# A change to a kernel

A Trainium2 kernel in raw Bass. Each change is traced through the code before it is run; then its result is given, and at the end why.

## The inputs

From the reference program:

~~~python
D_MODEL = 1024
BATCH = 1
SEQ = 1024
DEPTH = 1
ATTN_HEADS = 4
ATTN_QK_DIM = 64
ATTN_V_DIM = 2 * ATTN_QK_DIM
ATTN_WIDTH = ATTN_HEADS * ATTN_V_DIM
QK_COLS = ATTN_HEADS * ATTN_QK_DIM
Q_BLOCK = 128
CONV_WIDTH = D_MODEL // 4
CONV_KERNEL = 31
SSM_WIDTH = D_MODEL // 4
SSM_GROUP = 16
SSM_GROUPS = SSM_WIDTH // SSM_GROUP
SSM_STATE = 64
MIX_WIDTH = ATTN_WIDTH + CONV_WIDTH + SSM_WIDTH
IN_COLS = 4 * QK_COLS + ATTN_WIDTH + 2 * CONV_WIDTH + SSM_WIDTH
REL_BUCKETS = 32
REL_MAX_EXACT = REL_BUCKETS // 2
REL_MAX_DIST = 128
N_EXPERT_GROUPS = 4
EXPERTS_PER_GROUP = 8
N_EXPERTS = N_EXPERT_GROUPS * EXPERTS_PER_GROUP
TOP_K_IN_GROUP = 2
EXPERT_FF = D_MODEL // 2
MOE_BLOCK = 256
RMS_EPS = 1e-6
LN_EPS = 1e-5
kernel_name = "hymba_diffattn_conformer_s5_hmoe"
~~~

The reference program's inputs, by name, type and shape:

~~~text
x: float32 [1, 1024, 1024]
rel_bias: float32 [32, 4]
ln1_g: float32 [1, 1024]
w_in: float32 [1, 1024, 2304]
lam_q1: float32 [1, 64]
lam_k1: float32 [1, 64]
lam_q2: float32 [1, 64]
lam_k2: float32 [1, 64]
subln_g: float32 [1, 128]
conv_w: float32 [1, 31, 256]
conv_b: float32 [1, 256]
conv_ln_g: float32 [1, 256]
conv_ln_b: float32 [1, 256]
ssm_lam_re: float32 [1, 16, 64]
ssm_lam_im: float32 [1, 16, 64]
ssm_log_dt: float32 [1, 16]
ssm_b_re: float32 [1, 16, 64, 16]
ssm_b_im: float32 [1, 16, 64, 16]
ssm_c_re: float32 [1, 16, 16, 64]
ssm_c_im: float32 [1, 16, 16, 64]
ssm_d: float32 [1, 256]
ssm_glu_w: float32 [1, 256, 256]
ssm_glu_b: float32 [1, 256]
w_out: float32 [1, 1024, 1024]
ln2_g: float32 [1, 1024]
group_router_w: float32 [1, 1024, 4]
group_router_b: float32 [1, 4]
expert_router_w: float32 [1, 1024, 32]
expert_router_b: float32 [1, 32]
w_gate: float32 [1, 32, 1024, 512]
w_up: float32 [1, 32, 1024, 512]
w_down: float32 [1, 32, 512, 1024]
final_g: float32 [1024]
~~~

## The kernel

This version passes the check below. Parts that the changes do not touch are left out, as marked.

~~~python
import math
from contextlib import ExitStack
import numpy as np
import concourse.bass as bass
import concourse.mybir as mybir
from concourse.mybir import ActivationFunctionType as ACT
from concourse.mybir import AluOpType as ALU
from concourse.mybir import AxisListType as AX
F32 = mybir.dt.float32
BF16 = mybir.dt.bfloat16
I32 = mybir.dt.int32
U32 = mybir.dt.uint32
P = 128
D = 1024
L = 1024
KD = D // P
NT = L // P
HEADS, DK, DV = 4, 64, 128
CH = 256
TAPS = 31
GROUPS, GCH, STATES = 16, 16, 64
PAIRS = GROUPS // 2
CHUNK = 8
NC = L // CHUNK
SCAN_STEPS = int(math.log2(NC))
WCH = 256
BUCKETS = 32
EXPERTS, EGROUPS, EPG, FF = 32, 4, 8, 512
FK = FF // P
HALF = P // 2
MAXBLK = EXPERTS + 2 * L // HALF
EXTRA = MAXBLK - EXPERTS
AHEAD = 4
NBLK = MAXBLK + AHEAD
SLOTS = 3
SLOT = 3 * KD * FF
RMS_EPS, LN_EPS = 1e-6, 1e-5
SCALE = DK ** -0.5
LAM_INIT = 0.8 - 0.6 * math.exp(0.0)
NEG = -1e30
TWO_PI = (6.28125, 0.0019350051879882812, 3.019915981956753e-07)
ROUND = 12582912.0
PI = 3.1415925
CHUNKS = [(1024, "v"), (2048, "ssm"), (1280, "v"), (1792, "gate"), (1536, "a"),
          (0, "qk"), (128, "qk"), (512, "qk"), (640, "qk")]
def units():
    out = []
    for c, (_, kind) in enumerate(CHUNKS):
        if kind in ("ssm", "v"):
            out += [(c, kind, i) for i in range(NT)]
        else:
            out += [(c, kind, i) for i in range(4)]
    return out
UNITS = units()
LAST_UNIT = {c: max(n for n, u in enumerate(UNITS) if u[0] == c) for c in range(len(CHUNKS))}
EARLY_UNITS = len(UNITS) - 2
MISC = ([("conv_to_tok", i) for i in range(4)] + [("ssm_to_ch", i) for i in range(4)]
        + [("conv_to_ch", i) for i in range(4)] + [("glu", i) for i in range(4)] + [("head", i) for i in range(NT)])
FIRST_HEAD = MISC.index(("head", 0))
NI = HEADS * NT
ITERS = 4 * (NT - 1) + 18
def parts(k):
    return 1 if k // HEADS < 4 else 2
def parts_before(k):
    return sum(parts(j) for j in range(k))
def tile_at(k, off):
    t, r = divmod(k - off, HEADS)
    return t if r == 0 and 0 <= t < NT else None
def unit_bank(u):
    return 4 + u % 4 if u < EARLY_UNITS - 2 else 6 if u == EARLY_UNITS - 2 else 7
def misc_bank(n):
    return 4 + n % 2 if n < 12 else 5
def build(nc, t):
    with ExitStack() as ctx:
        def sb(name, shape, dt=F32):
            return ctx.enter_context(nc.sbuf_tensor(name, shape, dt))
        def sem(name):
            return ctx.enter_context(nc.semaphore(name))
        sums = nc.dram_tensor("sum_rows", [2, L, D], F32, kind="Internal").ap()
        x2_dram = sums[0]
        band_rows = nc.dram_tensor("band_rows", [HEADS, P, 384], F32, kind="Internal").ap()
        toep_rows = nc.dram_tensor("toep_rows", [GROUPS, GCH, 2 * P], F32, kind="Internal").ap()
        h2_dram = nc.dram_tensor("h2_rows", [L, D], F32, kind="Internal").ap()
        h2_half = h2_dram.rearrange("n (h d) -> (n h) d", h=2)
        y2_half = sums.rearrange("r n (h d) -> (r n h) d", h=2)
        RD = sb("RD", [P, 8192])
        band = sb("band", [P, HEADS, 256])
        xr = sb("xr", [P, 1024])
        W = sb("W", [P, 40960])
        RA = W[:, 0:8192]
        RB = W[:, 8192:16384]
        RE = W[:, 16384:20480]
        RC = W[:, 20480:24576]
        RF = W[:, 24576:32768]
        RG = W[:, 32768:40960]
# ... lines 96 to 110 left out
        UT = RG[:, 2048:4096].rearrange("p (g c) -> p g c", g=GROUPS)
        XR = RG[:, 4096:5120].rearrange("p (a c) -> p a c", a=PAIRS)
        XI = RG[:, 5120:6144].rearrange("p (a c) -> p a c", a=PAIRS)
# ... lines 114 to 120 left out
        TG = RE[:, 2048:4096].rearrange("p (g n) -> p g n", g=GROUPS)
        CAR = RD[:, 0:1152].rearrange("p (a t h) -> p a t h", a=PAIRS, t=9)
        CAI = RD[:, 1152:2304].rearrange("p (a t h) -> p a t h", a=PAIRS, t=9)
        VBR = RD[:, 6144:7168].rearrange("p (a i h) -> p a i h", a=PAIRS, i=CHUNK)
        VBI = RD[:, 7168:8192].rearrange("p (a i h) -> p a i h", a=PAIRS, i=CHUNK)
        s0 = 2304
        def scratch(n):
            nonlocal s0
            s0 += n
            assert s0 <= 4096
            return RD[:, s0 - n:s0]
# ... lines 132 to 134 left out
        BBR = scratch(128).rearrange("p (a h) -> p a h", a=PAIRS)
        BBI = scratch(128).rearrange("p (a h) -> p a h", a=PAIRS)
        PWR = scratch(72).rearrange("p (t a) -> p t a", a=PAIRS)
        PWI = scratch(72).rearrange("p (t a) -> p t a", a=PAIRS)
        RVR = scratch(64).rearrange("p (t a) -> p t a", a=PAIRS)
        RVI = scratch(64).rearrange("p (t a) -> p t a", a=PAIRS)
# ... lines 141 to 153 left out
        actT = RD[:, 2560:2816]
        actb = RD[:, 2816:3072]
        yb = [RD[:, 3072:3584], RD[:, 3584:4096]]
        ylast = RD[:, 4096:4608]
        ends = RD[:, 5376:5376 + EXPERTS].bitcast(I32)
        counts_i = RD[:, 5664:5671].bitcast(I32)
        cur = RD[:, 5680:5681].bitcast(U32)
        pdump = RD[:, 5690:5690 + 2 + AHEAD]
        stab = RD[:, 5408:5408 + (1 + SLOTS) * MAXBLK].bitcast(I32).rearrange("p (n b) -> p n b", n=1 + SLOTS)
        down1 = RD[:, 6144:8192].rearrange("p (k n) -> p k n", k=FK)
        upgate1 = W[:, 3 * SLOT:3 * SLOT + KD * FF].rearrange("p (k g n) -> p k g n", k=KD, g=2)
        x3 = W[:, 2 * SLOT:2 * SLOT + NT * D].rearrange("p (t n) -> p t n", t=NT)
        y0 = W[:, 0:NT * D].rearrange("p (t n) -> p t n", t=NT)
        def slot_up(s):
            return W[:, s * SLOT:s * SLOT + KD * FF].rearrange("p (h k n) -> p h k n", h=2, k=KD // 2)
        def slot_gate(s):
            return W[:, s * SLOT + KD * FF:s * SLOT + 2 * KD * FF].rearrange("p (h k n) -> p h k n", h=2, k=KD // 2)
        def slot_down(s):
            return W[:, s * SLOT + 2 * KD * FF:(s + 1) * SLOT].rearrange("p (h k n) -> p h k n", h=2, k=FK // 2)
        r0 = 0
        def route(n):
            nonlocal r0
            r0 += n
            assert r0 <= 8192
            return RD[:, r0 - n:r0]
# ... lines 179 to 182 left out
        MM = route(512).rearrange("p (r n) -> p r n", r=16)
        MP = route(512).rearrange("p (r n) -> p r n", r=16)
        RK = route(256).rearrange("p (t n) -> p t n", t=NT)
# ... lines 186 to 194 left out
        def rrv(name, n=None):
            return RR[name]
# ... lines 197 to 218 left out
        PDR = sb("PDR", [P, SCAN_STEPS, PAIRS])
        PDI = sb("PDI", [P, SCAN_STEPS, PAIRS])
        mhalf = sb("mhalf", [P, NT])
# ... lines 222 to 227 left out
        ms3 = sb("ms3", [P, NT])
        ms3v = sb("ms3v", [P, NT])
        rstd3 = sb("rstd3", [P, NT])
# ... lines 231 to 239 left out
        iotai = RG[:, 0:128].bitcast(I32)
        iotaf = sb("iotaf", [P, P])
        padrow = sb("padrow", [P, 1])
        toki = RG[:, 128:136].bitcast(I32)
        tokf = sb("tokf", [P, NT])
        tabi = sb("tabi", [P, 2, NBLK], U32)
        tabg = xr[:, 0:NBLK]
        psum = ctx.enter_context(nc.psum_tensor("psum", [P, 8, 512], F32))
        def bank(i):
            return psum[:, i, :]
        def banks(i, n):
            return psum[:, i:i + n, :].rearrange("p b n -> p (b n)")
# ... lines 252 to 348 left out
        cur_c = sem("cur_c")
# ... lines 350 to 359 left out
        ex_ye = sem("ex_ye")
        x2_out = [sem(f"x2_out{i}") for i in range(3)]
        tail_y = sem("tail_y")
        zero_ok = sem("zero_ok")
        zero_out = sem("zero_out")
        scat_out = [sem(f"scat_out{i}") for i in range(2)]
        moe_done = sem("moe_done")
        fg_in = sem("fg_in")
        y_in = [sem(f"y_in{i}") for i in range(NT)]
        x3_ok = sem("x3_ok")
        ms3_ok = sem("ms3_ok")
        ms3v_ok = sem("ms3v_ok")
        rstd3_ok = sem("rstd3_ok")
        fin_ok = sem("fin_ok")
        fin_out = sem("fin_out")
        g2x = g2e[:, :].rearrange("p (h c) -> p c h", h=2).unsqueeze(3)
        fgb = band[:, :, :].rearrange("p h n -> p (h n)")
        def bc(ap, shape):
            return ap.to_broadcast(shape)
        def vec(name, **kw):
            return t[name].rearrange("o (k p) -> (o p) k", **kw)
# ... lines 381 to 412 left out
        SET_N = len(set_loads)
        PAR_N = len(par_loads)
        block = ctx.enter_context(nc.Block())
        @block.sync
        def _(sp):
            def load_chunk(c):
                base, kind = CHUNKS[c]
                if c >= 3:
                    sp.wait_ge(unit_ps, LAST_UNIT[c - 3] + 1)
                rows = t["w_in"][0].rearrange("(k p) n -> p k n", p=P)
                if kind != "qk":
                    sp.dma_start(win[:, c % 3], rows[:, :, base:base + WCH]).then_inc(win_in[c % 3], 16)
                    return
                for q in range(4):
                    col = base + CH * (q % 2) + DK * (q // 2)
                    sp.dma_start(win[:, c % 3, :, DK * q:DK * q + DK], rows[:, :, col:col + DK]).then_inc(win_in[c % 3], 16)
            for i in range(NT):
                sp.dma_start(xt[:, i, :], t["x"][0, i * P:(i + 1) * P, :]).then_inc(x_in[i], 16)
                if i in (1, 3, 5):
                    load_chunk(i // 2)
            sp.wait_ge(zero_ok, 1)
            sp.dma_start(sums[1].rearrange("(t p) n -> p t n", p=P), bc(RE[:, 0:1024].unsqueeze(1), [P, NT, D])).then_inc(zero_out, 16)
            sp.wait_ge(band_row, 1)
            sp.dma_start(band_rows, bc(brow[:, :].unsqueeze(1), [HEADS, P, 384])).then_inc(band_dram, 16)
            sp.wait_ge(band_dram, 16)
            sp.dma_start(band[:, :, :], bass.AP(tensor=band_rows.tensor, offset=P - 1,
                                                ap=[[383, P], [384 * P, HEADS], [1, 256]])).then_inc(band_in, 16)
            sp.wait_ge(k_ev, 1)
            sp.wait_ge(kz_ok, 1)
# ... lines 442 to 454 left out
            def expert(p):
                return EPG * (p % EGROUPS) + p // EGROUPS
            def load_up(p):
                sp.dma_start(slot_up(p % SLOTS), t["w_up"][0, expert(p)].rearrange("(h p k) n -> p h k n", h=2, p=P)).then_inc(wug_in[p % SLOTS], 16)
            def load_gate(p):
                sp.dma_start(slot_gate(p % SLOTS), t["w_gate"][0, expert(p)].rearrange("(h p k) n -> p h k n", h=2, p=P)).then_inc(wug_in[p % SLOTS], 16)
            def load_down(p):
                sp.dma_start(slot_down(p % SLOTS), t["w_down"][0, expert(p)].rearrange("(h p k) n -> p h k n", h=2, p=P)).then_inc(wd_in[p % SLOTS], 16)
            def load_x(i):
                sp.dma_start(xa[:, i % 2, :], t["x"][0, i * P:(i + 1) * P, :]).then_inc(xa_in[i % 2], 16)
# ... lines 465 to 474 left out
            for i in range(NT):
                sp.wait_ge(x2_ok, 2 * i + 2)
                sp.dma_start(x2_dram[i * P:(i + 1) * P, :], x2[:, i % 3, :]).then_inc(x2_out[i % 3], 16)
                if i + 2 < NT:
                    load_x(i + 2)
# ... lines 480 to 482 left out
                if i == 5:
# ... lines 484 to 487 left out
                    load_down(1)
                    sp.dma_start(fgb, t["final_g"].rearrange("(o d) -> o d", o=1).to_broadcast([P, D])).then_inc(fg_in, 16)
            load_up(2)
            load_gate(2)
# ... lines 492 to 495 left out
            def last_of(p):
                return sp.value_load(ends[0:1, p:p + 1], min_val=1, max_val=MAXBLK)
# ... lines 498 to 504 left out
                if p > SLOTS:
                    sp.wait_ge(ex_y, gone[p - 1])
                    load_down(p - 1)
            sp.wait_ge(moe_done, 2 + AHEAD)
            for i in range(NT):
                sp.dma_start(x3[:, i, :], sums[0, i * P:(i + 1) * P, :]).then_inc(y_in[i], 16)
                sp.dma_start(y0[:, i, :], sums[1, i * P:(i + 1) * P, :]).then_inc(y_in[i], 16)
            for i in range(NT):
                sp.wait_ge(fin_ok, i + 1)
                sp.dma_start(t["out"][0, i * P:(i + 1) * P, :], x3[:, i, :]).then_inc(fin_out, 16)
            sp.wait_ge(fin_out, 16 * NT)
        @block.gpsimd
        def _(pool):
            n = [0]
            def link(ins):
                n[0] += 1
                ins.then_inc(pool_c, 1)
                pool.wait_ge(pool_c, n[0])
            link(pool.memset(ident[:, :], 0.0))
            pool.affine_select(out=ident[:, :], in_=ident[:, :], compare_op=ALU.not_equal, fill=1.0, base=0,
                               pattern=[[-1, P]], channel_multiplier=1).then_inc(const_ok, 1)
            pool.memset(mhalf[:, :], -0.5).then_inc(const_ok, 1)
            for r in range(4):
                pool.wait_ge(msv_ok, r + 1)
                if r == 0:
                    pool.wait_ge(const_ok, 2)
                pool.tensor_tensor(rstd[:, 2 * r:2 * r + 2], msv[:, 2 * r:2 * r + 2], mhalf[:, 0:2], ALU.pow)\
                    .then_inc(rstd_ok, 1)
            pool.memset(RE[:, 0:1024], 0.0).then_inc(zero_ok, 1)
            pool.memset(ksb[:, :, 0:P], 0.0).then_inc(kz_ok, 1)
            link(pool.memset(onesb[:, :], 1.0))
            link(pool.memset(tri[:, :], 1.0))
# ... lines 537 to 549 left out
            pool.wait_ge(uT_ps, 4)
            pool.tensor_tensor(uc, uc, bc(dbc.rearrange("p (g h) -> p g h", h=GCH).unsqueeze(2), [P, GROUPS, CHUNK, GCH]), ALU.mult).then_inc(ud_ok, 1)
            pool.wait_ge(vin_ev, 4)
            pool.wait_ge(toep_dram, 64)
# ... lines 554 to 573 left out
            pool.wait_ge(ln_var, 1)
            pool.tensor_tensor(lnr[:, :], lnv[:, :], mhalf[:, :], ALU.pow).then_inc(ln_rstd, 1)
            def head_scale(i):
                pool.wait_ge(head_var, i + 1)
                pool.tensor_tensor(hrstd[:, :, i], hssv[:, :, i], mhalf[:, 0:HEADS], ALU.pow).then_inc(head_rstd, 1)
                pool.wait_ge(head_rstd, i + 1)
                o = mixT[:, 0:HEADS, i * P:(i + 1) * P]
                pool.tensor_tensor(o, o, bc(hrstd[:, :, i].unsqueeze(2), [P, HEADS, DV]), ALU.mult).then_inc(head_o, 1)
            for k in range(ITERS):
                i = tile_at(k, 7)
# ... lines 584 to 586 left out
                if i is not None:
                    pool.wait_ge(ms2v_ok, i + 1)
                    pool.tensor_tensor(rstd2[:, i:i + 1], ms2v[:, i:i + 1], mhalf[:, 0:1], ALU.pow).then_inc(rstd2_ok, 1)
            pool.wait_ge(tab_ps, 1)
            pool.wait_ge(h2_out, 16 * NT)
            def gather(b):
                pool.indirect_dma_start(xg[b % AHEAD], None, h2_half,
                                        bass.IndirectOffsetOnAxis(ap=tabi[:, 0, b:b + 1], axis=0),
                                        bounds_check=2 * L - 1, oob_is_err=False).then_inc(gather_in[b % AHEAD], 16)
            def scatter(rows, y, done):
                pool.indirect_dma_start(y2_half, bass.IndirectOffsetOnAxis(ap=rows, axis=0), y, None,
                                        bounds_check=4 * L - 1, oob_is_err=False, compute_op=ALU.add).then_inc(done, 16)
            def block_io(b):
                pool.wait_ge(ex_xT, b + 1)
                gather(b + AHEAD)
                if b:
                    pool.wait_ge(ex_ye, b)
                    scatter(tabi[:, 1, b - 1:b], yb[(b - 1) % 2], scat_out[(b - 1) % 2])
            pool.wait_ge(idx_ok, 1)
            for b in range(AHEAD):
                gather(b)
            pool.wait_ge(zero_out, 16)
            for s in range(3):
                pool.wait_ge(x2_out[s], 16 * ((NT - 1 - s) // 3 + 1))
            for b in range(EXPERTS):
                block_io(b)
            more = pool.value_load(counts_i[0:1, 0:1], min_val=0, max_val=EXTRA)
            def extra(k):
                if k < EXTRA:
                    with pool.If(more > k):
                        block_io(EXPERTS + k)
                        extra(k + 1)
                        pool.nop()
            extra(0)
            pool.tensor_copy(cur[:, 0:1], tabi[:, 1, bass.ds(more + (EXPERTS - 1), 1)]).then_inc(cur_c, 1)
            pool.wait_ge(tail_y, 1)
            pool.wait_ge(cur_c, 1)
            scatter(cur[:, 0:1], ylast, scat_out[0])
            got = [pool.value_load(counts_i[0:1, 1 + n:2 + n], min_val=16, max_val=16 * MAXBLK) for n in range(AHEAD + 2)]
            for n, done in enumerate(gather_in + scat_out):
                pool.wait_ge(done, got[n])
                pool.tensor_tensor(pdump[:, n:n + 1], mhalf[:, 0:1], mhalf[:, 0:1], ALU.add).then_inc(moe_done, 1)
            for i in range(NT):
                pool.wait_ge(ms3v_ok, i + 1)
                pool.tensor_tensor(rstd3[:, i:i + 1], ms3v[:, i:i + 1], mhalf[:, 0:1], ALU.pow).then_inc(rstd3_ok, 1)
        @block.scalar
        def _(act):
            n = [0]
            def link(ins):
                n[0] += 1
                ins.then_inc(act_c, 1)
                act.wait_ge(act_c, n[0])
# ... lines 639 to 684 left out
            for i in range(4):
                act.wait_ge(uT_ps, i + 1)
                act.activation(UT[:, 4 * i:4 * i + 4, :].rearrange("p g c -> p (g c)"), bank(i), ACT.Copy).then_inc(uT_ev, 1)
            act.wait_ge(zero_out, 16)
            for i in range(4):
                act.wait_ge(wi_ps, i + 1)
                dst = (WinR, WinI)[i // 2]
# ... lines 692 to 746 left out
            def exps(k, m):
                nk = (k // HEADS + 1) * P
                far = max(nk - 256, 0)
                p = p1[k % 3] if m == 0 else p2[k % 2]
                st_ = smx[:, k % 2, m, :]
                nm = st_[:, 2:3] if far else st_[:, 0:1]
                act.wait_ge(nm_ok, 2 * k + m + 1)
                ins = act.activation(p[:, far:nk], p[:, far:nk], ACT.Exp, bias=nm, scale=-1.0, accum_out=st_[:, 4:5])
                if far:
                    ins = act.activation(p[:, 0:far], banks(2 * m, 2)[:, 0:far], ACT.Exp,
                                         bias=nm, scale=SCALE, accum_out=st_[:, 5:6])
                ins.then_inc(e_ok, 1)
            def p_evac(k, part):
                n = min(k // HEADS + 1 - 4 * part, 4)
                act.wait_ge(pT_ps, parts_before(k) + part + 1)
                if part == 0 and k >= 2:
                    act.wait_ge(o_ps, k - 1)
                act.activation(pT[k % 2][:, 4 * part:4 * part + n, :].rearrange("p k n -> p (k n)"),
                               bank(4)[:, 0:n * P], ACT.Copy).then_inc(pT_ev, 1)
            def o_evac(k):
                i, h = k // HEADS, k % HEADS
                src = bank(6)[:, 0:P]
                scale = rl[:, k % 8, 0:1]
                act.wait_ge(o_ps, k + 1)
                if k:
                    act.wait_ge(head_ss, k)
                act.activation(mixT[:, h, i * P:(i + 1) * P], src, ACT.Copy, scale=scale)
                act.activation(bank(6)[:, P:2 * P], src, ACT.Square, scale=scale, accum_out=hss[:, h, i:i + 1]).then_inc(head_ss, 1)
# ... lines 775 to 802 left out
            def tables(b):
                at = slice(b, b + 1) if isinstance(b, int) else bass.ds(b, 1)
                base = act.value_load(stab[0:1, 0, at], min_val=0, max_val=(SLOTS - 1) * SLOT)
                loads = [act.value_load(stab[0:1, 1 + n, at], min_val=1, max_val=EXPERTS) for n in range(SLOTS)]
                return base, [act.snap(v * 16) for v in loads]
            def down_copy(base, loads, used):
                for n in range(SLOTS):
                    act.wait_ge(wd_in[n], loads[n])
                if used is not None:
                    act.wait_ge(ex_y, used)
                src = W[:, bass.ds(base + 2 * KD * FF, FK * D)].rearrange("p (k d n) -> p k d n", k=FK, d=2)
                act.activation(down1, src[:, :, 1, :], ACT.Copy).then_inc(ex_cd, 1)
            def silu_gate(b):
                act.wait_ge(ex_u, b)
                act.activation(actb, bank(2)[:, 256:512], ACT.Silu).then_inc(ex_s, 1)
            def actT_evac(done):
                act.wait_ge(ex_aT, done)
                act.activation(actT, bank(1)[:, 0:256], ACT.Copy).then_inc(ex_aTe, 1)
            def y_evac(y, src, b, down, s, scat, done):
                gate = tabg[:, b:b + 1] if isinstance(b, int) else tabg[:, bass.ds(b, 1)]
                act.wait_ge(ex_y, down)
                if scat is not None:
                    act.wait_ge(scat_out[s], scat)
                act.activation(y, src, ACT.Copy, scale=gate).then_inc(done, 1)
            def step(j, s):
                b, prev, b1 = j * 2 + s, j * 2 + s - 1, j * 2 + s + 1
                scat = (j - 1 + s) * 16
                if not isinstance(b, int):
                    b, prev, b1, scat = [act.snap(v) for v in (b, prev, b1, scat)]
                base, loads = tables(b)
                silu_gate(b1)
                if not (isinstance(b, int) and b == 0):
                    y_evac(yb[1 - s], bank(4 + (1 - s)), prev, b, 1 - s,
                           None if isinstance(scat, int) and scat <= 0 else scat, ex_ye)
                down_copy(base, loads, None if isinstance(b, int) and b == 0 else b)
                actT_evac(b1)
# ... lines 839 to 845 left out
            def extra(k):
                if k < EXTRA:
                    with act.If(more > k):
                        step((EXPERTS + k) // 2, k % 2)
                        extra(k + 1)
                        act.nop()
            extra(0)
            y_evac(ylast, bank(6), act.snap(more + (EXPERTS - 1)), act.snap(more + EXPERTS), 0, None, tail_y)
            for i in range(NT):
                act.wait_ge(x3_ok, i + 1)
                if i:
                    act.wait_ge(ms3_ok, i)
                act.activation(banks(0, 2), x3[:, i, :], ACT.Square, accum_out=ms3[:, i:i + 1]).then_inc(ms3_ok, 1)
        @block.tensor
        def _(pe):
# ... lines 861 to 1020 left out
            def turn(k, part):
                i = k // HEADS
                if part == 0:
                    pe.wait_ge(p_ok, k + 1)
                if k or part:
                    pe.wait_ge(pT_ev, parts_before(k) + part)
                for c in range(4 * part, min(4 * part + 4, i + 1)):
                    ins = pe.transpose(bank(4)[:, P * (c % 4):P * (c % 4) + P], p1[k % 3][:, c * P:(c + 1) * P], ident[:, :])
                ins.then_inc(pT_ps, 1)
            def times_v(k):
                i, h = k // HEADS, k % HEADS
                pe.wait_ge(pT_ev, parts_before(k + 1))
                if k:
                    pe.wait_ge(head_ss, k)
                for c in range(i + 1):
                    ins = pe.matmul(bank(6)[:, 0:P], pT[k % 2][:, c, :], vtok[:, c, h * DV:(h + 1) * DV],
                                    start=c == 0, stop=c == i)
                ins.then_inc(o_ps, 1)
# ... lines 1039 to 1059 left out
            def h2_turn(i, b):
                if b == 0:
                    pe.wait_ge(h2_ok, i + 1)
                    pe.wait_ge(misc_ev, FIRST_HEAD + min(i + 2, NT))
                else:
                    pe.wait_ge(h2T_half, i + 1)
                if i:
                    pe.wait_ge(lg_ok, i)
                for c in range(4):
                    ins = pe.transpose(bank(5)[:, P * c:P * c + P], mixT[:, 4 * b + c, i * P:(i + 1) * P], ident[:, :])
                ins.then_inc(h2T_ps, 1)
            def logits(i):
                pe.wait_ge(h2T_ok, i + 1)
                pe.wait_ge(misc_ev, FIRST_HEAD + min(i + 3, NT))
                if i == 0:
                    pe.wait_ge(rw_in, 32)
                for c in range(KD):
                    ins = pe.matmul(bank(5)[:, 0:36], h2T[:, c, :], rw[:, c, :], start=c == 0, stop=c == KD - 1)
                ins.then_inc(lg_ps, 1)
# ... lines 1079 to 1116 left out
            ins.then_inc(tab_ps, 1)
            def xT(q, got):
                pe.wait_ge(gather_in[q], got)
                for c in range(4):
                    ins = pe.transpose(bank(0)[:, P * c:P * c + P], xg[q].rearrange("p (n k) -> p k n", k=4)[:, c, :], ident[:, :])
                ins.then_inc(ex_xT, 1)
            def slot_base(b):
                at = slice(b, b + 1) if isinstance(b, int) else bass.ds(b, 1)
                return pe.value_load(stab[0:1, 0, at], min_val=0, max_val=(SLOTS - 1) * SLOT)
            def up_gate(base, part):
                for k in range(4 * part, 4 * part + 4):
                    x = xgT[:, P * (k % 4) + HALF * (k // 4):P * (k % 4) + HALF * (k // 4) + HALF]
                    near = W[:, bass.ds(base + FF * k, 2 * KD * FF)].rearrange("p (g n) -> p g n", g=2)[:, :, 0:FF // 2]
                    pe.matmul(bank(2)[0:HALF].rearrange("p (g n) -> p g n", g=2), x, near, start=k == 0, stop=k == KD - 1)
                    ins = pe.matmul(bank(2)[HALF:P], x, upgate1[:, k].rearrange("p g n -> p (g n)"), start=k == 0, stop=k == KD - 1)
                return ins
            def aT(a):
                pe.wait_ge(ex_a, a)
                for c in range(2):
                    ins = pe.transpose(bank(1)[:, P * c:P * c + P], actb.rearrange("p (n k) -> p k n", k=2)[:, c, :], ident[:, :])
                ins.then_inc(ex_aT, 1)
            def down(out, prev, b, freed):
                base = slot_base(prev)
                pe.wait_ge(ex_cd, b)
                pe.wait_ge(ex_aTe, b)
                if freed is not None:
                    pe.wait_ge(ex_ye, freed)
                for k in range(FK):
                    a = actT[:, P * (k % 2) + HALF * (k // 2):P * (k % 2) + HALF * (k // 2) + HALF]
                    pe.matmul(out[0:HALF], a, W[:, bass.ds(base + (2 * KD * FF + D * k), 512)], start=k == 0, stop=k == FK - 1)
                    ins = pe.matmul(out[HALF:P], a, down1[:, k, :], start=k == 0, stop=k == FK - 1)
                ins.then_inc(ex_y, 1)
# ... lines 1149 to 1176 left out
            def extra(k):
                if k < EXTRA:
                    with pe.If(more > k):
                        step((EXPERTS + k) // 4, k % 4)
                        extra(k + 1)
                        pe.nop()
# ... lines 1183 to 1187 left out
        def _(dve):
            n = [0]
            def link(ins):
                n[0] += 1
                ins.then_inc(dve_c, 1)
                dve.wait_ge(dve_c, n[0])
            def norm_pair(r):
                dve.wait_ge(ms_ok, 2 * r + 2)
                dve.tensor_scalar(msv[:, 2 * r:2 * r + 2], ms[:, 2 * r:2 * r + 2], 1.0 / D, RMS_EPS, ALU.mult, ALU.add)\
                   .then_inc(msv_ok, 1)
                dve.wait_ge(rstd_ok, r + 1)
                for i in (2 * r, 2 * r + 1):
                    dve.tensor_scalar(xt[:, i, :], xt[:, i, :], rstd[:, i:i + 1], None, ALU.mult).then_inc(xn_ok, 1)
            def hT_evac(i):
                dve.wait_ge(xT_ps, i + 1)
                if i == 0:
                    dve.wait_ge(g1_in, 16)
                for b in range(2):
                    dve.tensor_tensor(hT[:, 4 * b:4 * b + 4, i * P:(i + 1) * P],
                                      bank(2 * (i % 2) + b).rearrange("p (k n) -> p k n", k=4),
                                      bc(g1[:, 4 * b:4 * b + 4].unsqueeze(2), [P, 4, P]), ALU.mult).then_inc(hT_ok, 1)
            norm_pair(0)
            for r in range(1, 4):
# ... lines 1211 to 1254 left out
            link(dve.tensor_tensor(sv[:, 23, :], sv[:, 21, :], sv[:, 13, :], ALU.mult))
            def cmul(outr, outi, ar, ai, br, bi, t1, t2, t3, t4, neg=False):
                dve.tensor_tensor(t1, ar, br, ALU.mult)
                dve.tensor_tensor(t2, ai, bi, ALU.mult)
                dve.tensor_tensor(t3, ar, bi, ALU.mult)
                link(dve.tensor_tensor(t4, ai, br, ALU.mult))
                dve.tensor_tensor(outr, t1, t2, ALU.add if neg else ALU.subtract)
                link(dve.tensor_tensor(outi, t3, t4, ALU.subtract if neg else ALU.add))
            tm = [ctmp[:, 64 * q:64 * q + 32] for q in range(4)]
            def small(q, k):
                return tm[q][:, 0:8 * k].rearrange("p (t a) -> p t a", a=PAIRS)
# ... lines 1266 to 1317 left out
            def y_add(half):
                dve.wait_ge(y_ps, half + 1)
                for r in range(2):
                    src = bank(2 * r + half).rearrange("p (g j h) -> p j g h", g=4, j=CHUNK)
                    yv = yc[:, :, P * half:P * half + P].rearrange("p j (g r h) -> p r j g h", g=4, r=2)[:, r]
                    uv = uc[:, 8 * half:8 * half + 8].rearrange("p (g r) j h -> p r j g h", r=2)[:, r]
                    dve.tensor_tensor(yv, src, uv, ALU.add).then_inc(y_ev, 1)
# ... lines 1325 to 1339 left out
            def stats(k, m):
# ... lines 1341 to 1345 left out
                S = banks(2 * m, 2)
# ... lines 1347 to 1358 left out
            def combine(k):
                nk = (k // HEADS + 1) * P
                both = smx[:, k % 2]
                dve.wait_ge(e_ok, 2 * k + 2)
                if nk > 256:
                    link(dve.tensor_tensor(both[:, :, 4:5], both[:, :, 4:5], both[:, :, 5:6], ALU.add))
                link(dve.reciprocal(rl[:, k % 8, :].unsqueeze(2), both[:, :, 4:5]))
                link(dve.scalar_tensor_tensor(both[:, 0, 6:7], rl[:, k % 8, 1:2], lam[:, 1:2], both[:, 0, 4:5], ALU.mult, ALU.mult))
                a, b = p1[k % 3][:, 0:nk], p2[k % 2][:, 0:nk]
                dve.scalar_tensor_tensor(a, b, both[:, 0, 6:7], a, ALU.mult, ALU.add).then_inc(p_ok, 1)
            def x2_half(i, half):
                cols = slice(512 * half, 512 * half + 512)
                dve.wait_ge(proj_ps, 2 * i + half + 1)
                if half == 0:
                    dve.wait_ge(xa_in[i % 2], 16 * (i // 2 + 1))
                    if i >= 3:
                        dve.wait_ge(x2_out[i % 3], 16 * (i // 3))
                dve.tensor_tensor(x2[:, i % 3, cols], bank(7), xa[:, i % 2, cols], ALU.add).then_inc(x2_ok, 1)
            def h2_turned(i, b):
                dve.wait_ge(h2T_ps, 2 * i + b + 1)
                if i and b == 0:
                    dve.wait_ge(lg_ok, i)
                dve.tensor_tensor(h2T[:, 4 * b:4 * b + 4, :], bank(5).rearrange("p (k n) -> p k n", k=4),
                                  bc(g2k[:, 4 * b:4 * b + 4].unsqueeze(2), [P, 4, P]), ALU.mult).then_inc((h2T_half, h2T_ok)[b], 1)
            for k in range(ITERS):
                for half in range(2):
# ... lines 1385 to 1388 left out
                if i is not None:
                    dve.wait_ge(ms2_ok, i + 1)
                    dve.tensor_scalar(ms2v[:, i:i + 1], ms2[:, i:i + 1], 1.0 / D, RMS_EPS, ALU.mult, ALU.add).then_inc(ms2v_ok, 1)
                if k < NI:
                    stats(k, 0)
                    stats(k, 1)
                if k == 3:
                    dve.wait_ge(misc_ev, FIRST_HEAD)
                    gl = RG[:, 2048:4096]
                    link(dve.tensor_scalar(gl, gl, 0.5, 0.5, ALU.mult, ALU.add))
                    dve.tensor_tensor(RD[:, 6144:8192], RG[:, 4096:6144], gl, ALU.mult).then_inc(ssm_ok, 1)
                    dve.wait_ge(ssm_ok, 1)
                i = tile_at(k, 7)
                if i is not None:
                    dve.wait_ge(head_ss, HEADS * (i + 1))
                    dve.tensor_scalar(hssv[:, :, i], hss[:, :, i], 1.0 / DV, RMS_EPS, ALU.mult, ALU.add).then_inc(head_var, 1)
                if 1 <= k <= NI:
                    combine(k - 1)
# ... lines 1407 to 1455 left out
            link(ins)
            dve.tensor_tensor(edif.unsqueeze(2), me8[:, :, 1:2], me8[:, :, 0:1], ALU.subtract).then_inc(gd_ok, 1)
            for i in range(NT):
                ins = dve.max_index(ei8[:, i, :], me8[:, i, :], e8[:, i, :])
# ... lines 1460 to 1492 left out
            for r in range(2):
                c = slice(8 * r, 8 * r + 8)
                dve.tensor_tensor(slot1h[:, c, 0:HALF], bc(slot[:, c].unsqueeze(2), [P, 8, HALF]), bc(iotaf[:, 0:HALF].unsqueeze(1), [P, 8, HALF]), ALU.is_equal)
                dve.tensor_tensor(slot1h[:, c, HALF:P], bc(slot[:, c].unsqueeze(2), [P, 8, HALF]), bc(iotaf[:, 0:HALF].unsqueeze(1), [P, 8, HALF]), ALU.is_equal)
                link(dve.tensor_tensor(blk1h[:, c], bc(stp[:, c].unsqueeze(2), [P, 8, NBLK]), bc(iotaf[:, 0:NBLK].unsqueeze(1), [P, 8, NBLK]), ALU.is_equal))
                dve.tensor_tensor(bval[:, c, :, 0], blk1h[:, c], bc(tokv[:, c].unsqueeze(2), [P, 8, NBLK]), ALU.mult)
                dve.tensor_tensor(bval[:, c, :, 1], blk1h[:, c], bc(gates[:, c].unsqueeze(2), [P, 8, NBLK]), ALU.mult).then_inc(tab_ok, 1)
            nn = ovt[:, 160:166]
            dve.tensor_tensor(nn[:, 0:4], bc(bend[:, 31:32], [P, 4]), iotaf[:, 0:4], ALU.subtract)
            link(dve.scalar_tensor_tensor(nn[:, 4:6], iotaf[:, 0:2], -3.0, bc(bend[:, 31:32], [P, 2]), ALU.mult, ALU.add))
            dve.tensor_scalar(nn[:, 0:4], nn[:, 0:4], 7.0 - 1.5, 0.25, ALU.add, ALU.mult)
            link(dve.tensor_scalar(nn[:, 4:6], nn[:, 4:6], 2.0 - 0.5, 0.5, ALU.add, ALU.mult))
            link(dve.tensor_scalar(nn, nn, ROUND, ROUND, ALU.add, ALU.subtract))
            pos, third = ovt[:, 170:170 + MAXBLK], ovt[:, 240:240 + MAXBLK]
            lds = ovt[:, 310:310 + 2 * MAXBLK].rearrange("p (n b) -> p n b", n=2)
            before = RD[:, before0:before0 + MAXBLK * EXPERTS].rearrange("p (b n) -> p b n", b=MAXBLK)
            link(dve.tensor_tensor(before, bc(bend.unsqueeze(1), [P, MAXBLK, EXPERTS]), bc(iotaf[:, 0:MAXBLK].unsqueeze(2), [P, MAXBLK, EXPERTS]), ALU.is_le))
# ... lines 1510 to 1523 left out
            dve.wait_ge(tab_ps, 1)
            tab = bank(2)[:, 0:2 * NBLK].rearrange("p (n v) -> p v n", v=2)
            both = RD[:, 0:2 * NBLK].rearrange("p (n b) -> p n b", n=2)
            link(dve.tensor_scalar(both[:, 1, :], tab[:, 0, :], padrow[:, 0:1], None, ALU.add))
            dve.tensor_copy(tabi[:, 1, :], both[:, 1, :])
            link(dve.tensor_scalar(both[:, 0, :], both[:, 1, :], 2.0 * L - 0.5, -2.0 * L, ALU.is_ge, ALU.mult))
            dve.tensor_tensor(tabi[:, 0, :], both[:, 0, :], both[:, 1, :], ALU.add)
            dve.tensor_copy(tabg[:, :], tab[:, 1, :]).then_inc(idx_ok, 1)
            def tables(b):
                at = slice(b, b + 1) if isinstance(b, int) else bass.ds(b, 1)
                base = dve.value_load(stab[0:1, 0, at], min_val=0, max_val=(SLOTS - 1) * SLOT)
                loads = [dve.value_load(stab[0:1, 1 + n, at], min_val=1, max_val=EXPERTS) for n in range(SLOTS)]
                return base, [dve.snap(v * 32) for v in loads]
            def act_mul(done):
                dve.wait_ge(ex_s, done)
                dve.tensor_tensor(actb, bank(2)[:, 0:256], actb, ALU.mult).then_inc(ex_a, 1)
            def step(j, s):
# ... lines 1541 to 1555 left out
                dve.tensor_tensor(xgT.rearrange("p (c h n) -> p c h n", c=4, h=2), bank(0).rearrange("p (c h n) -> p c h n", c=4, h=2),
                                  bc(g2x, [P, 4, 2, HALF]), ALU.mult).then_inc(ex_xTe, 1)
                dve.tensor_copy(dst[:, :, 4:8], src[:, :, 4:8]).then_inc(ex_cu, 1)
            step(0, 0)
# ... lines 1560 to 1564 left out
            def extra(k):
                if k < EXTRA:
                    with dve.If(more > k):
                        step((EXPERTS + k) // 2, k % 2)
                        extra(k + 1)
                        dve.nop()
            extra(0)
            act_mul(dve.snap(more + EXPERTS))
            dve.wait_ge(fg_in, 16)
            for i in range(NT + 2):
                if i < NT:
                    dve.wait_ge(y_in[i], 32)
                    dve.tensor_tensor(x3[:, i, :], x3[:, i, :], y0[:, i, :], ALU.add).then_inc(x3_ok, 1)
                if 1 <= i <= NT:
                    dve.wait_ge(ms3_ok, i)
                    dve.tensor_scalar(ms3v[:, i - 1:i], ms3[:, i - 1:i], 1.0 / D, RMS_EPS, ALU.mult, ALU.add).then_inc(ms3v_ok, 1)
                if i >= 2:
                    dve.wait_ge(rstd3_ok, i - 1)
                    dve.scalar_tensor_tensor(x3[:, i - 2, :], x3[:, i - 2, :], rstd3[:, i - 2:i - 1], fgb, ALU.mult, ALU.mult).then_inc(fin_ok, 1)
_INS = ["x", "rel_bias", "ln1_g", "w_in", "lam_q1", "lam_k1", "lam_q2", "lam_k2", "subln_g", "conv_w", "conv_b",
        "conv_ln_g", "conv_ln_b", "ssm_lam_re", "ssm_lam_im", "ssm_log_dt", "ssm_b_re", "ssm_b_im", "ssm_c_re",
        "ssm_c_im", "ssm_d", "ssm_glu_w", "ssm_glu_b", "w_out", "ln2_g", "group_router_w", "group_router_b",
        "expert_router_w", "expert_router_b", "w_gate", "w_up", "w_down", "final_g"]
def bucket_onehot():
    rel = 255 - np.arange(384)
    n = np.maximum(rel, 0)
    exact = BUCKETS // 2
    nf = np.maximum(n, 1).astype(np.float32)
    large = exact + (np.log(nf / np.float32(exact)) / np.float32(math.log(128 / exact))
                     * np.float32(BUCKETS - exact)).astype(np.int32)
    bucket = np.where(n < exact, n, np.minimum(large, BUCKETS - 1))
    return ((bucket[None, :] == np.arange(BUCKETS)[:, None]) & (rel >= 0)[None, :]).astype(np.float32)
def kernel(**inputs):
# ... lines 1598 to 1604 left out
    for key, a in arrays.items():
        t[key[3:]] = nc.dram_tensor(key, a.shape, mybir.dt.from_np(a.dtype), kind="ExternalInput").ap()
    t["out"] = nc.dram_tensor("out", (1, L, D), F32, kind="ExternalOutput").ap()
# ... lines 1608 to 1611 left out
~~~

## The check

Each version is built for the chip and then run in the instruction-level simulator with its race detector on. The run must end, and the outputs must be finite and agree with the reference within bounds. A version can fail by a data race, a semaphore race, a deadlock, NaN or inf, wrong values, a read of memory that it has not written, or a refusal by the build. The simulator fills memory that was never written with NaN and refuses most reads of bytes that still belong to an earlier tile.

## Change 1, to the kernel above

~~~diff
--- before.py
+++ after.py
@@ -76,13 +76,12 @@
             return ctx.enter_context(nc.sbuf_tensor(name, shape, dt))
         def sem(name):
             return ctx.enter_context(nc.semaphore(name))
-        sums = nc.dram_tensor("sum_rows", [2, L, D], F32, kind="Internal").ap()
-        x2_dram = sums[0]
+        x2_dram = nc.dram_tensor("x2_rows", [L, D], F32, kind="Internal").ap()
         band_rows = nc.dram_tensor("band_rows", [HEADS, P, 384], F32, kind="Internal").ap()
         toep_rows = nc.dram_tensor("toep_rows", [GROUPS, GCH, 2 * P], F32, kind="Internal").ap()
         h2_dram = nc.dram_tensor("h2_rows", [L, D], F32, kind="Internal").ap()
         h2_half = h2_dram.rearrange("n (h d) -> (n h) d", h=2)
-        y2_half = sums.rearrange("r n (h d) -> (r n h) d", h=2)
+        x2_half = x2_dram.rearrange("n (h d) -> (n h) d", h=2)
         RD = sb("RD", [P, 8192])
         band = sb("band", [P, HEADS, 256])
         xr = sb("xr", [P, 1024])
@@ -158,12 +157,11 @@
         ends = RD[:, 5376:5376 + EXPERTS].bitcast(I32)
         counts_i = RD[:, 5664:5671].bitcast(I32)
         cur = RD[:, 5680:5681].bitcast(U32)
-        pdump = RD[:, 5690:5690 + 2 + AHEAD]
+        pdump = RD[:, 5690:5690 + 3 + AHEAD]
         stab = RD[:, 5408:5408 + (1 + SLOTS) * MAXBLK].bitcast(I32).rearrange("p (n b) -> p n b", n=1 + SLOTS)
         down1 = RD[:, 6144:8192].rearrange("p (k n) -> p k n", k=FK)
         upgate1 = W[:, 3 * SLOT:3 * SLOT + KD * FF].rearrange("p (k g n) -> p k g n", k=KD, g=2)
         x3 = W[:, 2 * SLOT:2 * SLOT + NT * D].rearrange("p (t n) -> p t n", t=NT)
-        y0 = W[:, 0:NT * D].rearrange("p (t n) -> p t n", t=NT)
         def slot_up(s):
             return W[:, s * SLOT:s * SLOT + KD * FF].rearrange("p (h k n) -> p h k n", h=2, k=KD // 2)
         def slot_gate(s):
@@ -242,7 +240,7 @@
         padrow = sb("padrow", [P, 1])
         toki = RG[:, 128:136].bitcast(I32)
         tokf = sb("tokf", [P, NT])
-        tabi = sb("tabi", [P, 2, NBLK], U32)
+        tabi = sb("tabi", [P, NBLK], U32)
         tabg = xr[:, 0:NBLK]
         psum = ctx.enter_context(nc.psum_tensor("psum", [P, 8, 512], F32))
         def bank(i):
@@ -360,13 +358,11 @@
         ex_ye = sem("ex_ye")
         x2_out = [sem(f"x2_out{i}") for i in range(3)]
         tail_y = sem("tail_y")
-        zero_ok = sem("zero_ok")
-        zero_out = sem("zero_out")
         scat_out = [sem(f"scat_out{i}") for i in range(2)]
+        scat_last = sem("scat_last")
         moe_done = sem("moe_done")
         fg_in = sem("fg_in")
-        y_in = [sem(f"y_in{i}") for i in range(NT)]
-        x3_ok = sem("x3_ok")
+        x3_in = [sem(f"x3_in{i}") for i in range(NT)]
         ms3_ok = sem("ms3_ok")
         ms3v_ok = sem("ms3v_ok")
         rstd3_ok = sem("rstd3_ok")
@@ -430,8 +426,6 @@
                 sp.dma_start(xt[:, i, :], t["x"][0, i * P:(i + 1) * P, :]).then_inc(x_in[i], 16)
                 if i in (1, 3, 5):
                     load_chunk(i // 2)
-            sp.wait_ge(zero_ok, 1)
-            sp.dma_start(sums[1].rearrange("(t p) n -> p t n", p=P), bc(RE[:, 0:1024].unsqueeze(1), [P, NT, D])).then_inc(zero_out, 16)
             sp.wait_ge(band_row, 1)
             sp.dma_start(band_rows, bc(brow[:, :].unsqueeze(1), [HEADS, P, 384])).then_inc(band_dram, 16)
             sp.wait_ge(band_dram, 16)
@@ -505,10 +499,9 @@
                 if p > SLOTS:
                     sp.wait_ge(ex_y, gone[p - 1])
                     load_down(p - 1)
-            sp.wait_ge(moe_done, 2 + AHEAD)
+            sp.wait_ge(moe_done, 3 + AHEAD)
             for i in range(NT):
-                sp.dma_start(x3[:, i, :], sums[0, i * P:(i + 1) * P, :]).then_inc(y_in[i], 16)
-                sp.dma_start(y0[:, i, :], sums[1, i * P:(i + 1) * P, :]).then_inc(y_in[i], 16)
+                sp.dma_start(x3[:, i, :], x2_dram[i * P:(i + 1) * P, :]).then_inc(x3_in[i], 16)
             for i in range(NT):
                 sp.wait_ge(fin_ok, i + 1)
                 sp.dma_start(t["out"][0, i * P:(i + 1) * P, :], x3[:, i, :]).then_inc(fin_out, 16)
@@ -530,7 +523,6 @@
                     pool.wait_ge(const_ok, 2)
                 pool.tensor_tensor(rstd[:, 2 * r:2 * r + 2], msv[:, 2 * r:2 * r + 2], mhalf[:, 0:2], ALU.pow)\
                     .then_inc(rstd_ok, 1)
-            pool.memset(RE[:, 0:1024], 0.0).then_inc(zero_ok, 1)
             pool.memset(ksb[:, :, 0:P], 0.0).then_inc(kz_ok, 1)
             link(pool.memset(onesb[:, :], 1.0))
             link(pool.memset(tri[:, :], 1.0))
@@ -591,21 +583,22 @@
             pool.wait_ge(h2_out, 16 * NT)
             def gather(b):
                 pool.indirect_dma_start(xg[b % AHEAD], None, h2_half,
-                                        bass.IndirectOffsetOnAxis(ap=tabi[:, 0, b:b + 1], axis=0),
+                                        bass.IndirectOffsetOnAxis(ap=tabi[:, b:b + 1], axis=0),
                                         bounds_check=2 * L - 1, oob_is_err=False).then_inc(gather_in[b % AHEAD], 16)
-            def scatter(rows, y, done):
-                pool.indirect_dma_start(y2_half, bass.IndirectOffsetOnAxis(ap=rows, axis=0), y, None,
-                                        bounds_check=4 * L - 1, oob_is_err=False, compute_op=ALU.add).then_inc(done, 16)
+            def add_rows(rows, y, done):
+                pool.indirect_dma_start(x2_half, bass.IndirectOffsetOnAxis(ap=rows, axis=0), y, None,
+                                        bounds_check=2 * L - 1, oob_is_err=False, compute_op=ALU.add).then_inc(done, 16)
             def block_io(b):
                 pool.wait_ge(ex_xT, b + 1)
                 gather(b + AHEAD)
                 if b:
                     pool.wait_ge(ex_ye, b)
-                    scatter(tabi[:, 1, b - 1:b], yb[(b - 1) % 2], scat_out[(b - 1) % 2])
+                    if b >= 2:
+                        pool.wait_ge(scat_out[b % 2], 16 * (b // 2))
+                    add_rows(tabi[:, b - 1:b], yb[(b - 1) % 2], scat_out[(b - 1) % 2])
             pool.wait_ge(idx_ok, 1)
             for b in range(AHEAD):
                 gather(b)
-            pool.wait_ge(zero_out, 16)
             for s in range(3):
                 pool.wait_ge(x2_out[s], 16 * ((NT - 1 - s) // 3 + 1))
             for b in range(EXPERTS):
@@ -618,14 +611,18 @@
                         extra(k + 1)
                         pool.nop()
             extra(0)
-            pool.tensor_copy(cur[:, 0:1], tabi[:, 1, bass.ds(more + (EXPERTS - 1), 1)]).then_inc(cur_c, 1)
+            pool.tensor_copy(cur[:, 0:1], tabi[:, bass.ds(more + (EXPERTS - 1), 1)]).then_inc(cur_c, 1)
+            got = [pool.value_load(counts_i[0:1, 1 + n:2 + n], min_val=16, max_val=16 * MAXBLK) for n in range(AHEAD + 2)]
             pool.wait_ge(tail_y, 1)
             pool.wait_ge(cur_c, 1)
-            scatter(cur[:, 0:1], ylast, scat_out[0])
-            got = [pool.value_load(counts_i[0:1, 1 + n:2 + n], min_val=16, max_val=16 * MAXBLK) for n in range(AHEAD + 2)]
+            pool.wait_ge(scat_out[1], got[AHEAD + 1])
+            pool.wait_ge(scat_out[0], got[AHEAD])
+            add_rows(cur[:, 0:1], ylast, scat_last)
             for n, done in enumerate(gather_in + scat_out):
                 pool.wait_ge(done, got[n])
                 pool.tensor_tensor(pdump[:, n:n + 1], mhalf[:, 0:1], mhalf[:, 0:1], ALU.add).then_inc(moe_done, 1)
+            pool.wait_ge(scat_last, 16)
+            pool.tensor_tensor(pdump[:, AHEAD + 2:AHEAD + 3], mhalf[:, 0:1], mhalf[:, 0:1], ALU.add).then_inc(moe_done, 1)
             for i in range(NT):
                 pool.wait_ge(ms3v_ok, i + 1)
                 pool.tensor_tensor(rstd3[:, i:i + 1], ms3v[:, i:i + 1], mhalf[:, 0:1], ALU.pow).then_inc(rstd3_ok, 1)
@@ -685,7 +682,6 @@
             for i in range(4):
                 act.wait_ge(uT_ps, i + 1)
                 act.activation(UT[:, 4 * i:4 * i + 4, :].rearrange("p g c -> p (g c)"), bank(i), ACT.Copy).then_inc(uT_ev, 1)
-            act.wait_ge(zero_out, 16)
             for i in range(4):
                 act.wait_ge(wi_ps, i + 1)
                 dst = (WinR, WinI)[i // 2]
@@ -852,7 +848,7 @@
             extra(0)
             y_evac(ylast, bank(6), act.snap(more + (EXPERTS - 1)), act.snap(more + EXPERTS), 0, None, tail_y)
             for i in range(NT):
-                act.wait_ge(x3_ok, i + 1)
+                act.wait_ge(x3_in[i], 16)
                 if i:
                     act.wait_ge(ms3_ok, i)
                 act.activation(banks(0, 2), x3[:, i, :], ACT.Square, accum_out=ms3[:, i:i + 1]).then_inc(ms3_ok, 1)
@@ -1499,7 +1495,7 @@
                 dve.tensor_tensor(bval[:, c, :, 1], blk1h[:, c], bc(gates[:, c].unsqueeze(2), [P, 8, NBLK]), ALU.mult).then_inc(tab_ok, 1)
             nn = ovt[:, 160:166]
             dve.tensor_tensor(nn[:, 0:4], bc(bend[:, 31:32], [P, 4]), iotaf[:, 0:4], ALU.subtract)
-            link(dve.scalar_tensor_tensor(nn[:, 4:6], iotaf[:, 0:2], -3.0, bc(bend[:, 31:32], [P, 2]), ALU.mult, ALU.add))
+            link(dve.scalar_tensor_tensor(nn[:, 4:6], iotaf[:, 2:4], -1.0, bc(bend[:, 31:32], [P, 2]), ALU.mult, ALU.add))
             dve.tensor_scalar(nn[:, 0:4], nn[:, 0:4], 7.0 - 1.5, 0.25, ALU.add, ALU.mult)
             link(dve.tensor_scalar(nn[:, 4:6], nn[:, 4:6], 2.0 - 0.5, 0.5, ALU.add, ALU.mult))
             link(dve.tensor_scalar(nn, nn, ROUND, ROUND, ALU.add, ALU.subtract))
@@ -1525,9 +1521,8 @@
             tab = bank(2)[:, 0:2 * NBLK].rearrange("p (n v) -> p v n", v=2)
             both = RD[:, 0:2 * NBLK].rearrange("p (n b) -> p n b", n=2)
             link(dve.tensor_scalar(both[:, 1, :], tab[:, 0, :], padrow[:, 0:1], None, ALU.add))
-            dve.tensor_copy(tabi[:, 1, :], both[:, 1, :])
             link(dve.tensor_scalar(both[:, 0, :], both[:, 1, :], 2.0 * L - 0.5, -2.0 * L, ALU.is_ge, ALU.mult))
-            dve.tensor_tensor(tabi[:, 0, :], both[:, 0, :], both[:, 1, :], ALU.add)
+            dve.tensor_tensor(tabi[:, :], both[:, 0, :], both[:, 1, :], ALU.add)
             dve.tensor_copy(tabg[:, :], tab[:, 1, :]).then_inc(idx_ok, 1)
             def tables(b):
                 at = slice(b, b + 1) if isinstance(b, int) else bass.ds(b, 1)
@@ -1571,16 +1566,13 @@
             extra(0)
             act_mul(dve.snap(more + EXPERTS))
             dve.wait_ge(fg_in, 16)
-            for i in range(NT + 2):
+            for i in range(NT + 1):
                 if i < NT:
-                    dve.wait_ge(y_in[i], 32)
-                    dve.tensor_tensor(x3[:, i, :], x3[:, i, :], y0[:, i, :], ALU.add).then_inc(x3_ok, 1)
-                if 1 <= i <= NT:
-                    dve.wait_ge(ms3_ok, i)
-                    dve.tensor_scalar(ms3v[:, i - 1:i], ms3[:, i - 1:i], 1.0 / D, RMS_EPS, ALU.mult, ALU.add).then_inc(ms3v_ok, 1)
-                if i >= 2:
-                    dve.wait_ge(rstd3_ok, i - 1)
-                    dve.scalar_tensor_tensor(x3[:, i - 2, :], x3[:, i - 2, :], rstd3[:, i - 2:i - 1], fgb, ALU.mult, ALU.mult).then_inc(fin_ok, 1)
+                    dve.wait_ge(ms3_ok, i + 1)
+                    dve.tensor_scalar(ms3v[:, i:i + 1], ms3[:, i:i + 1], 1.0 / D, RMS_EPS, ALU.mult, ALU.add).then_inc(ms3v_ok, 1)
+                if i >= 1:
+                    dve.wait_ge(rstd3_ok, i)
+                    dve.scalar_tensor_tensor(x3[:, i - 1, :], x3[:, i - 1, :], rstd3[:, i - 1:i], fgb, ALU.mult, ALU.mult).then_inc(fin_ok, 1)
 _INS = ["x", "rel_bias", "ln1_g", "w_in", "lam_q1", "lam_k1", "lam_q2", "lam_k2", "subln_g", "conv_w", "conv_b",
         "conv_ln_g", "conv_ln_b", "ssm_lam_re", "ssm_lam_im", "ssm_log_dt", "ssm_b_re", "ssm_b_im", "ssm_c_re",
         "ssm_c_im", "ssm_d", "ssm_glu_w", "ssm_glu_b", "w_out", "ln2_g", "group_router_w", "group_router_b",
~~~

### Trace

1. Hunks in order.
 - `sums` [2, L, D] becomes `x2_dram` [L, D]; `y2_half` (4L half rows) becomes `x2_half` (2L half rows).
 - `pdump` grows from 6 to 7 columns; `y0` goes.
 - `tabi` shrinks from [P, 2, NBLK] to [P, NBLK].
 - `zero_ok`, `zero_out`, `y_in` and `x3_ok` go; `scat_last` and `x3_in` come.
 - SP loses the zero store, waits for `3 + AHEAD`, and loads only `x3`.
 - Pool loses the RE memset and the `zero_out` wait. It gains a wait before each add after the first, and its tail moves `got` up and uses `scat_last`.
 - Activation loses the `zero_out` wait and waits on `x3_in[i]`.
 - DVE changes the `nn[:, 4:6]` formula, the `tabi` writes and the final loop.

2. DRAM rows. In the old code `tabi[:, 1]` held rows up to 4L-1, so a token's two choices landed in different rows. Row value minus 2L (when at least 2L-0.5) now serves both gather and add. Both choices of a token therefore add into the same x2 half row. Can a row appear twice in one DMA? The Trainium skill's DMA page says a duplicated destination loses an addend. A block belongs to one expert and a token's two experts are distinct, so each (token, half) appears once per block.

3. Padding rows. `padrow` and `tokv` are set in left-out lines. The old add skipped rows only above 4L-1. If the old pads were skipped, their value V is at least 4L, and V-2L is at least 2L, above the new bound 2L-1. Pads inside 4L would have repeated destinations in the old adds, and this cannot be seen. The same table already fed the gather with bound 2L-1, so its values convert to U32 as before.

4. Are adds of different blocks ordered? Two accumulates to one row lose an addend if they overlap, so each add must complete before the next is issued. `block_io(b)` issues the add of block b-1. Its predecessor, b-2, signals `scat_out[b % 2]`, and the wait is `16 * (b // 2)`.
 - b=1: add 0, no predecessor.
 - b=2: waits for `scat_out[0]` >= 16, that is add 0, then issues add 1 on `scat_out[1]`.
 - b=3: waits for `scat_out[1]` >= 16, add 1.
 - b=17: adds 1, 3, ..., 15 are 8, and the wait is 128.
 - b=32: adds 0, 2, ..., 30 are 16, and the wait is 256.
 - b=63: adds 1, ..., 61 are 31, and the wait is 496.
 
 Each threshold equals everything issued on that semaphore, so no partial mix of two DMAs can satisfy it. The chain covers b-3 and earlier as well.

5. First add against the x2 stores: the `x2_out[s]` loop stays. Stores are 3, 3, 2 for s=0, 1, 2, and `(7 - s)//3 + 1` gives 3, 3, 2. All 8 stores land before the first add.

6. Counts. With N blocks, adds 0..N-2 use `scat_out`: floor(N/2) on index 0, floor((N-1)/2) on index 1. The old index 0 also had `ylast`, one more. New inputs are N-2 and N-3, then (x + 1.5) * 0.5, rounded.
 - N=32: 31.5/2 = 15.75 gives 16; 30.5/2 = 15.25 gives 15. Needed: 16 and 15.
 - N=33: 16.25 gives 16; 15.75 gives 16. Needed: 16 and 16.
 - N=64: 31.75 gives 32; 31.25 gives 31. Needed: 32 and 31.
 
 The old formula at N=32 gave 16.75, so 17, which is 16 + 1. The removed increment is exactly accounted for. Values never fall below one, so `min_val=16` holds, given the factor 16 in left-out lines. `iotaf[:, 2:4]` is in the same tile as before and holds 2 and 3.

7. Moved `got` loads. Who wrote `counts_i` by then? The `nn` chain stands before the `tab_ps` wait on DVE, and `idx_ok` is incremented after it. Pool waited on `idx_ok`, and `more` is already read from the same tile before this point. The exact conversion line is left out. The loads now sit before the `tail_y` wait, but nothing writes the counts later in the printed code.

8. Tail. `scat_out[1]` and `scat_out[0]` reach their totals, so add N-2 is complete before `add_rows(cur, ylast, scat_last)`. `cur` is a Pool copy with `cur_c` waited, so the cross-core hazard is covered. `scat_last` reaches 16, then the seventh `moe_done` fires. Increments are 4 + 2 + 1 = 7 and SP waits for 7. The x3 loads thus follow every add.

9. Could the new wait hang? Activation in step b evacuates block b-1 and waits for `(j - 1 + s) * 16`. For b=4 (j=2, s=0) that is add 1, which Pool issues at `block_io(2)` once `ex_ye` is 2. Pool's added wait concerns only DMAs already issued. The gather is issued ahead of it. No cycle exists.

10. `pdump` is RD columns 5690 to 5696. `stab` ends at 5408 + 4*64 = 5664, counts at 5671, `cur` is 5680, and `down1` starts at 6144. None of these tiles is hit.

11. Removed zero block. The Pool memset wrote RE 0:1024, SP read it, and Activation's `zero_out` wait guarded the overwrite by the Win tiles. All three go together. Was the zeroed content read elsewhere? The Win evacuations follow `wi_ps`, and the guard shows that area being replaced by Activation. Some RE views are in left-out lines. The `kz_ok` memset and its wait remain.

12. Final loop on Activation. x3[:, i] is read after `x3_in[i]` >= 16, one DMA per semaphore, so full landing. Its writes into banks 0 and 1 formerly followed a DVE increment. Is DVE still clear of bank 0? The final `act_mul` increments `ex_a`, `aT` waits on it, then `ex_aTe`, `down`, `ex_y`, and Activation's `ylast` evacuation. DVE's bank 0 reads precede `act_mul` in its queue. PE transposes into bank 0 and the `down` chain lie partly in left-out lines, but x3 loads formerly depended on the same `moe_done`.

13. x3 occupies W 24576:32768, inside slot 2. Weight readers finish through `ex_y`, then `tail_y`, then `moe_done`. DVE weight copies precede its final `act_mul`.

14. DVE loop.
 - i=0: `ms3_ok` 1, writes ms3v[0].
 - i=4: `ms3_ok` 5, writes ms3v[4], waits for `rstd3_ok` 4, scales x3[3].
 - i=8: waits for `rstd3_ok` 8, scales x3[7].
 
 `fin_ok` totals 8, as SP expects. The in-place write follows Activation's read through `ms3_ok`, `ms3v_ok` and `rstd3_ok`. Activation's reuse of banks 0 and 1 waits on `ms3_ok` i.

15. Table indices: the largest gather is 63 + 4 = 67, below NBLK = 68. The dynamic column is at most 63.

16. Nothing found fails. The riskiest new access is the read-modify-write of shared x2 rows by successive blocks, closed by `pool.wait_ge(scat_out[b % 2], 16 * (b // 2))` and by the two total waits before `ylast`. What remains uncertain is the left-out pad value and RE views. The forecast is a pass.

Verdict before the run: it passes the check (chance of passing: 86 in 100).

### Result

The version passed the check. It also gave the right result on a Trainium2 chip.

## Why change 1 passed

A near version failed with a data race:

~~~text
RaceCondition: Single-core race (core 0)
READ(x2_rows) without proper synchronization with prior op WRITE(x2_rows) that updates scat_last to 16, but this READ only waited on scat_last >= 0. Both are SDMA packets (numbered per (queue, engine) ring, over the whole run, in the order their producers registered them): prior is packet #103 on SWDGE queue 0 (qPoolDynamic) engine 2; current is packets on HWDGE queue of SP (qSPDynamicHW) engines 0,1,2,3,4,5,6,7,8,9,10,11,12,13,14,15 (#175 on engine 0): different DMA queues, and nothing but a waited semaphore orders packets across queues. Remedy: wait the earlier DMA's semaphore before issuing [cut]
[cut]
~~~

From that version to this one:

~~~diff
--- before.py
+++ after.py
@@ -500,5 +500,5 @@
                     sp.wait_ge(ex_y, gone[p - 1])
                     load_down(p - 1)
-            sp.wait_ge(moe_done, 2 + AHEAD)
+            sp.wait_ge(moe_done, 3 + AHEAD)
             for i in range(NT):
                 sp.dma_start(x3[:, i, :], x2_dram[i * P:(i + 1) * P, :]).then_inc(x3_in[i], 16)
~~~

The easiest place to break is the end of the accumulate chain. The last add, `add_rows(cur[:, 0:1], ylast, scat_last)`, has its own semaphore, outside `gather_in + scat_out`.

Pool's loop over those six semaphores gives six `moe_done` increments, and none of them waits for `scat_last`. Only the seventh, after `pool.wait_ge(scat_last, 16)`, shows that the last add has landed. SP's `sp.wait_ge(moe_done, 3 + AHEAD)` asks for 7, so every x3 load follows it.

The near version asked for `2 + AHEAD`, which is 6. SP could then load `x2_dram` while the last add was writing. The message names that pair: a write of `x2_rows` updating `scat_last` to 16, and an SP-queue read that waited for `scat_last >= 0`.

In the kernel before the change, 6 was enough because the last scatter used `scat_out[0]`, whose total included it.

The deciding rule is in the message and in the Trainium skill's DMA page: only a waited completion semaphore orders DMAs on different queues.

Both choices of a token now add into one row. The waits `16 * (b // 2)` and the two totals before `ylast` therefore serialize the accumulates. No run without those waits is shown.

The trace in hindsight. The forecast was right. Step 8 decided it: 4 + 2 + 1 = 7 increments against a wait for 7, with the seventh behind `scat_last`. The near version shows that 6 fails. Recounted and correct: thresholds 128, 256 and 496 in step 4, the totals 16/15, 16/16 and 32/31 in step 6, and `pdump` ending at 5696. Step 16 ranks the add-to-add order as riskiest; the near fault was the add-to-load order, which step 8 had closed. Steps 2, 3, 11 and 12 rest partly on left-out lines: uniqueness inside a block, pad values, RE views and the users of bank 0. The clean simulator run and the right chip result settle these doubts for this input only.

To carry over. When a DMA moves to a new semaphore, recount the completion signals that its consumer waits for. The consumer's threshold must include the increment that follows the new semaphore's wait.
